# A change to a kernel

A Trainium2 kernel in raw Bass. Each change is traced through the code before it is run; then its result is given, and at the end why.

## The inputs

From the reference program:

~~~python
D_MODEL = 1024
BATCH = 1
SEQ = 256
DEPTH = 1
NORM_EPS = 1e-6
D_FF = 2816
ATTN_HEAD_DIM = 64
ATTN_HEADS_PER_GROUP = 4
ATTN_GROUPS = ((128, 1), (512, 4), (2048, 16))
N_ATTN_GROUPS = 3
ATTN_WIDTH = N_ATTN_GROUPS * ATTN_HEADS_PER_GROUP * ATTN_HEAD_DIM
ATTN_OUT_WIDTH = ATTN_HEADS_PER_GROUP * ATTN_HEAD_DIM
ROPE_THETA = 500000.0
ROPE_DIM = ATTN_HEAD_DIM // 4
RWKV_HEAD_DIM = 64
RWKV_WIDTH = D_MODEL
RWKV_HEADS = RWKV_WIDTH // RWKV_HEAD_DIM
DECAY_LORA = 64
ICLR_LORA = 64
GATE_LORA = 160
RWKV_GN_EPS = 64e-5
RWKV_STREAM = 3 * RWKV_WIDTH + DECAY_LORA + ICLR_LORA + GATE_LORA
IN_COLS = 3 * ATTN_WIDTH + RWKV_STREAM + 2 * D_MODEL
DEPTH_2 = 2
N_A_LAYERS = DEPTH_2 // 2
N_B_LAYERS = DEPTH_2 - N_A_LAYERS
RET_HEADS = 4
RET_QK_DIM = D_MODEL // RET_HEADS
RET_V_DIM = 2 * RET_QK_DIM
RET_CHUNK = 128
RET_ROT_BASE = 10000.0
ATT_HEADS = 8
ATT_HEAD_DIM = D_MODEL // ATT_HEADS
ROPE_DIM_2 = ATT_HEAD_DIM // 4
MOBA_BLOCK = 256
MOBA_TOPK = 3
MOBA_Q_CHUNK = 32
def setup_inputs(seed=0):
    out = dict(first_inputs(seed))
    for name, value in second_inputs(seed + 1).items():
        if name != "x":
            out[name + "_2"] = value
    return out
def setup_inputs(seed=0):
    import zlib
    import numpy as np
    out = dict(_drawn_inputs(seed))
    spreads = {}
    factors = {'gate_bias': 2.723,
     'rwkv_w2': 8.0,
     'kv_norm_2': 8.0,
     'attn_norm_2': 8.0,
     'router_group_b_2': 6.315,
     'router_expert_b_2': 6.409}
    for name, (base, spread) in spreads.items():
        noise = np.random.default_rng([zlib.crc32(name.encode()), seed]).standard_normal(out[name].shape)
        drawn = base * np.exp(spread * noise) if base else spread * noise
        out[name] = jnp.asarray(drawn.astype(out[name].dtype))
    for name, factor in factors.items():
        out[name] = (out[name] * factor).astype(out[name].dtype)
    return out
~~~

## The kernel

This version passes the check below. Parts that the changes do not touch are left out, as marked.

~~~python
from contextlib import ExitStack
import math
import numpy as np
import concourse.bass as bass
from concourse import mybir
F32 = mybir.dt.float32
F32R = mybir.dt.float32r
I32 = mybir.dt.int32
ALU = mybir.AluOpType
ACT = mybir.ActivationFunctionType
AX = mybir.AxisListType
P = 128
T = 256
NT = T // P
# ... lines 15 to 19 left out
RING = 3
# ... lines 21 to 25 left out
GROUPS, PER_GROUP = 4, 4
BLOCKS = GROUPS + 1
UNITS = BLOCKS * PER_GROUP
EXPERT_CHUNKS = 6
DIL_HEADS, DIL_GROUPS, DIL_DH = 4, 3, 64
RW_HEADS, RW_N = 16, 64
# ... lines 32 to 199 left out
for _name, _n in [("dil_swap", P), ("dil_cos", T), ("dil_sin", T), ("dil_mask0", 3 * P), ("dil_mask1", 3 * T),
                  ("near", P), ("off_low", P), ("triangles", 3 * P), ("ident_near", P // 2), (None, 0),
# ... lines 202 to 212 left out
def const_table():
# ... lines 214 to 220 left out
    pos = np.arange(T, dtype=np.float32)
    def rope(inv_freq, dh, half):
        ang = (pos[None, :] * inv_freq[:, None].astype(np.float32)).astype(np.float32)
# ... lines 224 to 237 left out
    ang = (pos[None, :] * inv[:, None]).astype(np.float32)
# ... lines 239 to 246 left out
    def near(a):
        return np.concatenate([a[:64, :64], a[64:, 64:]], 0)
    put("near", np.concatenate([near(up & same), near(up.T & same)], 1))
# ... lines 250 to 252 left out
    put("ident_near", near(np.eye(P)))
# ... lines 254 to 262 left out
class Steps:
    def __init__(self, eng, sem):
        self.eng, self.sem, self.n = eng, sem, 0
    def did(self, ins):
        ins.then_inc(self.sem, 1)
        self.n += 1
    def settle(self):
        self.eng.wait_ge(self.sem, self.n)
def two_blocks(nc, stream, params, consts, x_in, gate_bias, gains, out):
    ctx = ExitStack()
    with ctx:
        def sb(name, *shape):
            return ctx.enter_context(nc.sbuf_tensor(name, [P, *shape], F32))
        def sem(name):
            return ctx.enter_context(nc.semaphore(name))
# ... lines 278 to 291 left out
        ps = ctx.enter_context(nc.psum_tensor("ps", [P, 8, 512], F32))
        wk = [ps[:, b, :] for b in range(4)]
        acc = [ps[:, 4 + b, :] for b in range(4)]
# ... lines 295 to 322 left out
        landed = [sem(f"chunk_landed{s}") for s in range(RING + DEEP)]
        w_high_ready, w_low_ready, tiles_used = sem("w_high_ready"), sem("w_low_ready"), sem("tiles_used")
        x_high_ready, x_low_ready = sem("x_high_ready"), sem("x_low_ready")
        hidden_whole, hidden_high = sem("hidden_whole"), sem("hidden_high")
        first_tables, second_tables = sem("first_tables"), sem("second_tables")
        first_tile, ident_loaded, ones_ready = sem("first_tile"), sem("ident_loaded"), sem("ones_ready")
        x_loaded = [sem(f"x_loaded{t}") for t in range(NT)]
        tables_loaded, gain_loaded, bias_loaded = (sem(n) for n in ("tables_loaded", "gain_loaded", "bias_loaded"))
        acc_done, acc_read = sem("acc_done"), sem("acc_read")
        mid_sum, mid_std, mid_scaled = sem("mid_sum"), sem("mid_std"), sem("mid_scaled")
        norm_sum, norm_std, norm_scaled, norm_turned = (sem(n) for n in (
            "norm_sum", "norm_std", "norm_scaled", "norm_turned"))
        silu_done, hidden_ready = sem("silu_done"), sem("hidden_ready")
        rope_raw, rope_swapped, rope_used, rope_done = (sem(n) for n in (
            "rope_raw", "rope_swapped", "rope_used", "rope_done"))
        scores_ready, scores_read, bias_ready, exp_done, probs_ready, probs_turned, probsT_ready, heads_ready, \
            heads_read = (sem(n) for n in (
                "scores_ready", "scores_read", "bias_ready", "exp_done", "probs_ready", "probs_turned",
                "probsT_ready", "heads_ready", "heads_read"))
        dve_steps, act_steps = sem("dve_steps"), sem("act_steps")
        zeroed = sem("zeroed")
        lora_low, z_high, z_low, merge_high, merge_low, ret_high, ret_low = (sem(n) for n in (
            "lora_low", "z_high", "z_low", "merge_high", "merge_low", "ret_high", "ret_low"))
        z_copied, z_shifted = sem("z_copied"), sem("z_shifted")
        lora_act, lora_done, lora_by_act, lora_by_dve, lora_keys = (sem(n) for n in (
            "lora_act", "lora_done", "lora_by_act", "lora_by_dve", "lora_keys"))
        kk_squared, kk_summed, kk_root, kk_inverse, kk_spread, kk_done = (sem(n) for n in (
            "kk_squared", "kk_summed", "kk_root", "kk_inverse", "kk_spread", "kk_done"))
        cum_done, decays_done, rk_done, rk_summed, bonus_done, keys_decayed, r_done, v_turned, v_tok, bk_turned, \
            bk_tok = (sem(n) for n in (
                "cum_done", "decays_done", "rk_done", "rk_summed", "bonus_done", "keys_decayed", "r_done", "v_turned",
                "v_tok", "bk_turned", "bk_tok"))
        lane_pe = [sem(f"lane_pe{i}") for i in range(4)]
        lane_dve = [sem(f"lane_dve{i}") for i in range(4)]
        lane_act = [sem(f"lane_act{i}") for i in range(4)]
        lane_pool = [sem(f"lane_pool{i}") for i in range(4)]
        y_centred, y_squared, y_var, y_std, y_normed, y_turned, y_affine, z_done = (sem(n) for n in (
            "y_centred", "y_squared", "y_var", "y_std", "y_normed", "y_turned", "y_affine", "z_done"))
        x_scaled, rot_read, rot_done, rs_ready, rs_masked, o_ready, o_summed, o_std, o_normed, ret_y_done, ret_turned \
            = (sem(n) for n in (
                "x_scaled", "rot_read", "rot_done", "rs_ready", "rs_masked", "o_ready", "o_summed", "o_std",
                "o_normed", "ret_y_done", "ret_turned"))
        turned_by_act, turned_by_dve, routed, group_known, ranked, slots_ready, overflow_known, moe_tables = (
            sem(n) for n in ("turned_by_act", "turned_by_dve", "routed", "group_known", "ranked", "slots_ready",
                             "overflow_known", "moe_tables"))
        route_shifted, route_exp, route_diff, route_exp2, combine_ready, combine_turned, weights_ready = (
            sem(n) for n in ("route_shifted", "route_exp", "route_diff", "route_exp2", "combine_ready",
                             "combine_turned", "weights_ready"))
        gathered, picked_high, picked_low, slots_turned, slots_copied = (sem(n) for n in (
            "gathered", "picked_high", "picked_low", "slots_turned", "slots_copied"))
        expert_silu, expert_hidden, expert_turned, expert_high, expert_low, out_high, out_low, moe_summed = (
# ... lines 374 to 379 stand in the diff
        STAGES = 18
        SIGNALLED = (2, 3, 4, 5, 6, 7, 9, 10, 11, 12, 13, 14, 15, 16, 18)
        BY_DVE, BY_ACT = (2, 3, 5, 6, 7, 11, 13, 15, 16), (4, 5, 6, 9, 10, 12, 14, 18)
        def by_pe(g, st):
            return len(SIGNALLED) * g + sum(n <= st for n in SIGNALLED)
        def by_dve(g, st):
            return len(BY_DVE) * g + min(g, 4) + sum(n <= st for n in BY_DVE) + (st == 18 and g < 4)
        def by_act(g, st):
            return len(BY_ACT) * g + sum(n <= st for n in BY_ACT)
        def solve_order(g):
            everyone = (0, 1, 2, 3)
            if g:
                return [(st, everyone) for st in range(1, STAGES + 1)]
            return [(st, lanes) for lanes in ((0, 1), (2, 3)) for st in range(1, 6)] + \
                [(st, everyone) for st in range(6, STAGES + 1)]
        class Att:
            def __init__(self, base, heads, groups, dh, scale, mask, q, k, v, outT):
# ... lines 397 to 420 left out
        both = slice(0, 3 * P)
# ... lines 422 to 447 left out
        near, dT_, dd_, LO = ([l[:, at:at + n] for l in lane] for at, n in ((0, P), (0, 64), (64, 64), (P, P)))
# ... lines 449 to 457 left out
        zT = pairs(1)
        gate_a, gate_r, gbias, merged = (A(i) for i in (8, 9, 4, 5))
        head_ones = con_("head_ones")
        ret_q, ret_k = pairs(0), pairs(1)
        ret_v, ret_g, ret_y = (A(i, 2).rearrange("p (t n) -> p t n", t=NT) for i in (2, 4, 6))
        ret_sT = A(8)[:, 0:4 * 384].rearrange("p (h n) -> p h n", h=RET_HEADS)
        ret_tmp = A(9).rearrange("p (a f t) -> p a f t", a=4, f=2)
        ret_ss, ret_std = small[:, 130:138], small[:, 138:146]
        route_sil, route_hid = A(10)[:, 0:512], A(10)[:, 512:1024]
        moe_gain, moe_table = A(9)[:, 0:D], A(9)[:, D:D + MOE_TABLE]
        tri, iota, all_ones = (moe_table[:, n * P:n * P + P] for n in range(3))
        xT = pairs(8)
        ones = A(7)[:, 0:2 * P]
        scratch = A(7)[:, 0:256]
        last_toks = A(7)[:, 256:256 + T]
        outs_high, outs_low = (t[:, 4:8, :].rearrange("p k t -> p (k t)") for t in (x_high, x_low))
        slots = A(6)[:, 0:NT * BLOCKS * P].rearrange("p (t b n) -> p t b n", t=NT, b=BLOCKS)
# ... lines 475 to 480 stand in the diff
        LAST = UNITS - 1
        def turned_hidden(t, u):
            at = 8 + 4 * (BLOCKS % 2) if u == LAST else 0
            return t[:, at:at + 2, :].rearrange("p k t -> p (k t)")
        def toks_of(b):
            return x_low[:, b, :] if b in (2, 3) else x_high[:, 2 + b % 4, :]
        gain_row = A(0)[:, 0:D]
        @block.sync
        def _(sp):
            first = START["moe0"] // RING
            for tok in range(NT):
                sp.dma_start(x[:, tok, :], x_in[tok * P:tok * P + P, :]).then_inc(x_loaded[tok], 16)
            sp.dma_start(con[:, 0:KEPT], consts[:, 0:KEPT]).then_inc(ident_loaded, 16)
            sp.dma_start(ring[:, 0, 0:TW], stream[0][:, 0:TW]).then_inc(first_tile, 16)
            sp.dma_start(par[:, :], params).then_inc(tables_loaded, 16)
            sp.dma_start(ring[:, 0, TW:CH], stream[0][:, TW:CH]).then_inc(landed[0], 16)
            for s in range(1, RING):
                sp.dma_start(ring[:, s, :], stream[s]).then_inc(landed[s], 16)
            sp.dma_start(con[:, KEPT:FIRST_END], consts[:, KEPT:FIRST_END]).then_inc(first_tables, 16)
            with sp.Fori(1, first) as i:
# ... lines 501 to 508 left out
            def experts(l):
                c0, s0 = START[f"moe{l}"], STORED[f"moe{l}"]
                for n, (u, part) in enumerate(ORDER):
# ... lines 512 to 516 left out
                    if u < GROUPS * PER_GROUP:
                        fetch(c0 + n, stream[s0 + EXPERT_CHUNKS * u + part])
                    else:
                        if (u, part) == (GROUPS * PER_GROUP, 0):
                            sp.wait_ge(overflow_known, l + 1)
                            group = sp.value_load(overflow_group[0:1, l:l + 1], min_val=0, max_val=GROUPS - 1)
                        at = s0 + EXPERT_CHUNKS * (u - GROUPS * PER_GROUP) + part
                        fetch(c0 + n, stream[bass.ds(group * (EXPERT_CHUNKS * PER_GROUP) + at, 1), :, :]
                              .rearrange("a p n -> p (a n)"))
            for c in range(RING * first, START["moe0"]):
# ... lines 527 to 537 left out
        def _(pool):
# ... lines 539 to 553 left out
            assert narrow * 12 == 2 * START["dil_v"]
            with pool.Fori(1, narrow) as i:
                for t in range(12):
                    low(t, i)
            for t in range(narrow * 12, narrow * 12 + 12):
                low(t)
            with pool.Fori(narrow + 1, before_solve) as i:
                for t in range(12):
                    low(t, i)
            for g in range(8):
                for st, lanes in solve_order(g):
                    if st != 2:
                        continue
                    for i in lanes:
                        pool.wait_ge(lane_dve[i], by_dve(g, 2))
                        nc.gpsimd.tensor_tensor(tT_[i], dT_[i], con_("ident_near"), ALU.add).then_inc(lane_pool[i], 1)
            with pool.Fori(before_solve, end // 12) as i:
                for t in range(12):
# ... lines 572 to 580 stand in the diff
                pe.wait_ge(w_low_ready, t + 1 if turn is None else turn * 12 + (t + 1))
            def project(t, dst, x0=0, turn=None, signal=True, rows=slice(0, P), k_tiles=KT, at=0, arriving=None):
                wait_tile(t, turn)
                for k in range(k_tiles):
                    if arriving is not None:
                        pe.wait_ge(x_high_ready, arriving + k + 1)
                    w = slice(at + k * P, at + k * P + P)
                    for n, (wp, xp) in enumerate(((w_high, x_high), (w_low, x_high), (w_high, x_low))):
                        if arriving is not None and n == 2:
                            pe.wait_ge(x_low_ready, arriving + k + 1)
                        mm = pe.matmul(dst, wp[rows, t % AHEAD, w], xp[rows, x0 + k, :],
                                       start=(k == 0 and n == 0), stop=(k == k_tiles - 1 and n == 2))
                if signal:
                    mm.then_inc(tiles_used, 1)
                return mm
            def project_pair(t, bank, x0=0, turn=None, arriving=None):
                project(t, bank[:, 0:T], x0, turn, arriving=arriving)
                project(t + 1, bank[:, T:2 * T], x0, turn)
            def project2(c, bank, x0=0, turn=None, arriving=None):
                project_pair(2 * c, bank, x0, turn, arriving)
            def add_rows(t, high, low, first, last, use, width=D, turn=None, toks=range(NT)):
                wait_tile(t, turn)
                for tok in toks:
                    ts = slice(tok * P, tok * P + P)
                    for n, (xp, wp) in enumerate(((high, w_high), (high, w_low), (low, w_high))):
                        for half in range(2):
                            b = 2 * tok + half
                            n0, n1 = half * 512, min(half * 512 + 512, width)
                            if first and n == 0 and use:
                                pe.wait_ge(acc_read, 4 * (use - 1) + b + 1)
                            mm = pe.matmul(acc[b][:, 0:n1 - n0], xp[:, ts], wp[:, t % AHEAD, n0:n1],
                                           start=(first and n == 0), stop=(last and n == 2))
# ... lines 613 to 651 left out
            def gated_block(name, groups, before_down=None):
# ... lines 653 to 656 left out
                def down(c, q, g, first=False, last=False, turn=None):
                    pe.wait_ge(hidden_ready, g0 + g + 1 if turn is None else turn * 2 + (g0 + g + 1))
                    for toks in ((0,), (1,)) if last else ((0, 1),):
                        for f in range(2):
                            add_rows(2 * c + f, hid_high[:, q, f, :], hid_low[:, q, f, :], first and f == 0,
# ... lines 662 to 666 left out
                down(c0 + 4, 0, 0, first=True)
# ... lines 668 to 696 left out
            def s_mix_in():
# ... lines 698 to 707 left out
                for r in range(4):
# ... lines 709 to 713 left out
                    for f in range(2):
                        w = slice((2 * r + f) * P, (2 * r + f) * P + P)
                        for n, (wp, xp) in enumerate(((w_high, x_high), (w_high, x_low), (w_low, x_high))):
                            for bank, rows in ((wb, slice(0, 64)), (ab, slice(64, 128))):
# ... lines 718 to 721 left out
                for r in range(4):
# ... lines 723 to 725 left out
                    for f in range(2):
                        w = slice((2 * r + f) * P, (2 * r + f) * P + P)
                        for rows, t, xt in ((slice(0, P), t_g, LORA_TILE + 1), (slice(0, P), t_g2, LORA_TILE + 2)):
# ... lines 729 to 837 left out
            def s_rwkv_solve():
                def unit(g, i):
                    h = 4 * (g % 4) + i
                    p, q, c = h // 2, h % 2, g // 4
                    return p, slice(64 * q, 64 * q + 64), c, slice(c * P, c * P + P), slice(64 * h, 64 * h + 64)
# ... lines 843 to 1039 left out
                accumulate("ret_out", START["ret_out"], 8, KT,
                           between={0: lows(1), 4: lows(2), 5: turn_two(2), 8: lows(3), 12: lows(4)}, by_token=2)
            def s_moe(l):
                name = f"moe{l}"
                t0 = 2 * START[name]
                gate_bank, up_bank = wk[0], wk[1]
                route_w = par_(f"route_w{l}", KT * ROUTE)
                norm(name)
                pe.wait_ge(acc_read, 4 * ACC[name])
                for k in range(KT):
                    if k % 2 == 0:
                        pe.wait_ge((turned_by_act, turned_by_dve)[k // 2 % 2], 2 * l + k // 4 + 1)
                    for tok in range(NT):
                        for s in (0, 64):
                            mm = pe.matmul(acc[tok][s:s + 64, 0:ROUTE], xT[:, k, tok * P + s:tok * P + s + 64],
                                           route_w[:, k * ROUTE:k * ROUTE + ROUTE], start=(k == 0), stop=(k == KT - 1))
                mm.then_inc(routed, 1)
                busy(3, acc[3])
# ... lines 1058 to 1071 stand in the diff
                            mm = pe.matmul(bank[:, k * P:k * P + P], xn[:, tok, at:at + P], slots[:, tok, b, :],
                                           start=(tok == 0), stop=(tok == NT - 1))
                    mm.then_inc(gathered, 1)
                def expand(bank, u, at, part):
                    t = t0 + at + part
                    high, low = picked(x_high, u // PER_GROUP), picked(x_low, u // PER_GROUP)
                    wait_tile(t)
                    for n in range(2):
                        k = slice((2 * part + n) * P, (2 * part + n) * P + P)
                        w = slice(n * D_EXPERT, n * D_EXPERT + D_EXPERT)
                        pe.matmul(bank, high[:, k], w_high[:, t % AHEAD, w], start=(part == 0 and n == 0), stop=False)
                        pe.matmul(bank, high[:, k], w_low[:, t % AHEAD, w], start=False, stop=False)
                        mm = pe.matmul(bank, low[:, k], w_high[:, t % AHEAD, w], start=False, stop=(part == 3 and n == 1))
                    mm.then_inc(tiles_used, 1)
                def gate(u, parts):
                    if 0 in parts:
                        b = u // PER_GROUP
                        pe.wait_ge(picked_low, 2 * (BLOCKS * l + b) + (2 if u else 1))
                        pe.wait_ge(expert_silu, UNITS * l + u)
                    for part in parts:
                        if u == 0 and part == 2:
                            pe.wait_ge(picked_low, 2 * BLOCKS * l + 2)
# ... lines 1094 to 1102 left out
                def down(u, parts):
                    b, j = u // PER_GROUP, u % PER_GROUP
                    if 0 in parts:
                        pe.wait_ge(expert_low, UNITS * l + u + 1)
                        if j == 0:
                            pe.wait_ge(out_low, 2 * (BLOCKS * l + b))
                    high, low = turned_hidden(x_high, u), turned_hidden(x_low, u)
                    for part in parts:
                        t = t0 + DOWN_AT[u] + part
                        f = slice(part * P, part * P + P)
                        wait_tile(t)
                        for n, (hp, wp) in enumerate(((high, w_high), (high, w_low), (low, w_high))):
                            for half in range(2):
                                cols = slice(half * 512, half * 512 + 512)
# ... lines 1117 to 1120 left out
                def down_by_half(u):
                    pe.wait_ge(expert_low, UNITS * l + u + 1)
                    high, low = turned_hidden(x_high, u), turned_hidden(x_low, u)
                    for half in range(2):
                        cols = slice(half * 512, half * 512 + 512)
                        for part in range(4):
                            t = t0 + DOWN_AT[u] + part
                            f = slice(part * P, part * P + P)
# ... lines 1129 to 1136 left out
                def scatter(b):
                    if b == 0:
                        pe.wait_ge(slots_copied, 4 * l + 3)
                        pe.wait_ge(weights_ready, l + 1)
                    if b == BLOCKS - 1:
                        pe.wait_ge(slots_copied, 4 * l + 4)
                    toks = toks_of(b)
                    for half in range(2):
                        cols = slice(half * 512, half * 512 + 512)
                        pe.wait_ge(out_low, 2 * (BLOCKS * l + b) + half + 1)
                        for tok in range(NT):
                            n = 2 * tok + half
                            pe.matmul(acc[n], toks[:, tok * P:tok * P + P], outs_high[:, cols],
                                      start=(b == 0), stop=False)
                            mm = pe.matmul(acc[n], toks[:, tok * P:tok * P + P], outs_low[:, cols],
                                           start=False, stop=(b == BLOCKS - 1))
                            if b == BLOCKS - 1:
                                mm.then_inc(acc_done if n < 3 else moe_summed, 1)
# ... lines 1155 to 1161 stand in the diff
                mm.then_inc(slots_turned, 1)
                up(0, range(3))
                pe.wait_ge(combine_ready, l + 1)
                for b in range(BLOCKS):
                    for tok in range(NT):
                        for s in (0, 64):
                            mm = pe.matmul(acc[3][s:s + 64, b * PER_GROUP:(b + 1) * PER_GROUP], slots[:, tok, b, s:s + 64],
                                           combine[:, tok, :], start=(tok == 0), stop=(tok == NT - 1))
                mm.then_inc(combine_turned, 1)
                up(0, [3])
                for u in range(1, LAST):
                    b, j = u // PER_GROUP, u % PER_GROUP
                    gate(u, [0, 1])
                    turn(u - 1)
                    gate(u, [2, 3])
                    down(u - 1, [0])
                    if j in (2, 3) and b + 1 < BLOCKS:
                        gather(b + 1, j - 2, up_bank)
                    down(u - 1, [1, 2, 3])
                    if j in (2, 3) and b + 1 < BLOCKS:
                        pe.wait_ge(picked_low, 2 * (BLOCKS * l + b + 1) + j - 1)
# ... lines 1183 to 1195 left out
                scatter(BLOCKS - 1)
# ... lines 1197 to 1288 left out
        def _(act):
# ... lines 1290 to 1480 left out
            def s_rwkv_solve():
                for g in range(8):
                    for st, lanes in solve_order(g):
                        if st not in BY_ACT:
                            continue
                        for i in lanes:
# ... lines 1487 to 1493 left out
                            if st == 4:
                                act.wait_ge(lane_pool[i], g + 1)
                                ins = nc.scalar.activation(near[i], acc[i][:, 256:384], ACT.Copy)
                            elif st == 5:
                                ins = nc.scalar.activation(near[i], a[:, 0:P], ACT.Copy)
# ... lines 1499 to 1606 left out
            def moe_constants(l):
                act.dma_start(moe_gain, gains[2 + l:3 + l, :].broadcast_to((P, D))).then_inc(moe_tables, 16)
                act.dma_start(moe_table, consts[:, NCONST:NCONST + MOE_TABLE]).then_inc(moe_tables, 16)
            def s_moe(l):
# ... lines 1611 to 1619 left out
                e4, e1 = scratch[:, 100:108], scratch[:, 150:152]
                nc.scalar.activation(e4, e4, ACT.Exp).then_inc(route_exp, 1)
                def pick(b, half, bank):
                    act.wait_ge(gathered, 2 * (BLOCKS * l + b) + half + 1)
# ... lines 1624 to 1631 left out
                def copy_out(b):
                    if b < BLOCKS - 1:
                        used(t0 + DOWN_AT[PER_GROUP * b + 3] + 4)
                    for half in range(2):
                        if b == BLOCKS - 1:
# ... lines 1637 to 1646 left out
                nc.scalar.activation(e1, e1, ACT.Exp).then_inc(route_exp2, 1)
# ... lines 1648 to 1653 left out
                for u in range(1, UNITS):
# ... lines 1655 to 1658 left out
                    if j in (2, 3) and b + 1 < BLOCKS:
# ... lines 1660 to 1663 left out
                    if u == 2 * PER_GROUP:
                        act.wait_ge(slots_copied, 4 * l + 3)
                        nc.scalar.activation(toks_of(BLOCKS - 1), last_toks, ACT.Copy).then_inc(slots_copied, 1)
# ... lines 1667 to 1669 left out
                copy_out(BLOCKS - 1)
                used(t0 + 2 * EXPERT_CHUNKS * UNITS)
            def s_moba():
# ... lines 1673 to 1680 left out
                def exps(h):
                    act.wait_ge(bias_ready, u0 + h + 1)
                    s, bias, total = prob[:, h % 4, both], pair_of(150, h), pair_of(154, h)
                    nc.scalar.activation(s[:, 0:P], s[:, 0:P], ACT.Exp, bias=bias[:, 0:1], scale=MOBA_DH ** -0.5,
                                         accum_out=total[:, 0:1])
                    nc.scalar.activation(s[:, P:3 * P], s[:, P:3 * P], ACT.Exp, bias=bias[:, 1:2], scale=MOBA_DH ** -0.5,
                                         accum_out=total[:, 1:2]).then_inc(exp_done, 1)
# ... lines 1688 to 1734 left out
        def _(dve):
            own = Steps(dve, dve_steps)
            nc.vector.memset(small[:, 9:10], 64e-5)
            for n in range(4):
                nc.vector.memset(small[:, 12 + n:13 + n], 4.0 - n)
                nc.vector.memset(small[:, 200 + n:201 + n], float(n))
            nc.vector.memset(small[:, 8:9], EPS).then_inc(zeroed, 1)
            nc.vector.memset(ones, 1.0).then_inc(ones_ready, 1)
            def norm(name, gain=None):
                n = NORM[name]
                for tok in range(NT):
                    dve.wait_ge(norm_std, NT * n + tok + 1)
                    own.did(nc.vector.reciprocal(rstd[:, tok:tok + 1], std[:, tok:tok + 1]))
                    own.settle()
# ... lines 1749 to 1768 left out
            def add_to_x(name, last_chunk, scale, gain=None):
                for b in range(4):
                    wait_acc(name, last_chunk, b)
                    part = x[:, b // 2, b % 2 * 512:b % 2 * 512 + 512]
                    nc.vector.scalar_tensor_tensor(out=part, in0=acc[b], scalar=scale, in1=part, op0=ALU.mult,
                                                   op1=ALU.add).then_inc(acc_read, 1)
# ... lines 1775 to 1802 left out
            def rope_one(name, m, dst, cos, sin):
# ... lines 1804 to 1809 left out
                own.did(nc.vector.tensor_tensor(d, r, cs, ALU.mult))
# ... lines 1811 to 1813 left out
                own.settle()
                dve.wait_ge(rope_used, base + m + 1)
                nc.vector.tensor_tensor(d, d, tmp, ALU.add).then_inc(rope_done, 1)
# ... lines 1817 to 1829 left out
            def shift(s, bank, outs, mus, rows=P):
                dve.wait_ge(z_copied, s + 1)
                for f, mu in enumerate(mus):
                    ins = nc.vector.scalar_tensor_tensor(
                        out=outs[f], in0=bank[0:rows, f * T:f * T + T], scalar=mu_left[0:rows, mu:mu + 1],
                        in1=zprev[0:rows, (s + 1) % 2, f, :], op0=ALU.mult, op1=ALU.add)
# ... lines 1836 to 1843 left out
            def receptance(j):
# ... lines 1845 to 1851 left out
                for f in range(2):
                    p = 2 * j + f
                    ins = nc.vector.scalar_tensor_tensor(
# ... lines 1855 to 1858 left out
                keys, four = K8[:, 2 * j:2 * j + 2, :], slice(4 * j, 4 * j + 4)
# ... lines 1860 to 1862 left out
            def s_mix_in():
                a, t0 = dil, 2 * START["lora_qk"]
                TT, STT, TS = nc.vector.tensor_tensor, nc.vector.scalar_tensor_tensor, nc.vector.tensor_scalar
                def op(ins):
                    own.did(ins)
                    own.settle()
# ... lines 1869 to 1871 left out
                TS(mu_left, par_("mu", 27), -1.0, 1.0, ALU.mult, ALU.add)
                TS(ka_left, par_("rwkv_k_a"), -1.0, 1.0, ALU.mult, ALU.add)
                nc.vector.memset(zprev[:, :, :, 0:1], 0.0).then_inc(zeroed, 1)
                op(nc.vector.memset(A(3), 1.0))
                own.did(nc.vector.memset(by_chunk(3)[:, :, 0:1], 0.0))
                shift(0, acc[0], [zlora[:, 0, :], zlora[:, 1, :]], [24, 25])
                shift(1, acc[1], [zlora[:, 2, :]], [26])
                def lora_split():
# ... lines 1880 to 1882 left out
                    ins = TT(x_low[:, LORA_TILE:LORA_TILE + 3, :], zlora, high.bitcast(F32), ALU.subtract)
# ... lines 1884 to 1893 left out
                own.settle()
                dve.wait_ge(lora_by_act, 4)
                C = by_chunk(2)
                op(nc.vector.tensor_tensor_scan(A(2), A(3), A(2), 0.0, ALU.mult, ALU.add))
# ... lines 1898 to 1901 left out
                op(TT(endf, last, midc[:, :, 0], ALU.subtract))
                op(TT(endf, endf, midc[:, :, 1], ALU.add))
                TT(C, C, mid.unsqueeze(2).broadcast_to((P, 2 * PAIRS, P)), ALU.subtract).then_inc(cum_done, 1)
# ... lines 1905 to 1909 left out
                def masked(u):
# ... lines 1911 to 1916 left out
                    TT(s, wkf[:, 0:w], con_(a.mask[i]), ALU.add).then_inc(scores_read, 1)
                    dve.wait_ge(scores_read, u + 1)
                    op(nc.vector.tensor_reduce(row_max(u), s, AX.X, ALU.max))
                    TS(row_bias(u), row_max(u), -a.scale, None, ALU.mult).then_inc(bias_ready, 1)
                def normalised(u):
# ... lines 1922 to 1925 left out
                    TS(s, s, row_rsum(u), None, ALU.mult).then_inc(probs_ready, 1)
                def evacuate(u):
# ... lines 1928 to 1932 left out
                    TT(a.outT(x_low, h, i), bank, a.outT(x_high, h, i).bitcast(F32), ALU.subtract).then_inc(heads_read, 1)
# ... lines 1934 to 1937 left out
                def widen(j):
                    wide = kk_wide.rearrange("p (h n) -> p h n", n=RW_N)
                    nc.vector.tensor_copy(wide, kk_inv[:, 8 * j:8 * j + 8].unsqueeze(2).broadcast_to((P, 8, RW_N)))                        .then_inc(kk_inverse, 1)
                def inverse():
                    dve.wait_ge(kk_root, 1)
                    op(TS(kk_inv, kk_inv, 1e-12, None, ALU.max))
                    op(nc.vector.reciprocal(kk_inv, kk_inv))
                    widen(0)
                def keys(j):
                    dve.wait_ge(kk_spread, j + 1)
                    for f in range(2):
                        p = 2 * j + f
                        own.did(STT(out=kk_part[:, f, :], in0=K8[:, p, :], scalar=par_("rwkv_k_k")[:, p:p + 1],
# ... lines 1951 to 1954 left out
                    own.settle()
                    n = slice(4 * j, 4 * j + 4)
                    k4 = kk_part.rearrange("p f (c t) -> p (f c) t", c=2)
                    STT(out=AR[:, n, 0, 1:P], in0=k4[:, :, 1:P], scalar=-1.0, in1=by_chunk(2)[:, n, 0:P - 1],
                        op0=ALU.mult, op1=ALU.mult)
                    STT(out=AR[:, n, 0, 0], in0=k4[:, :, 0], scalar=-1.0, in1=startf[:, n], op0=ALU.mult, op1=ALU.mult)
                    own.did(TT(part(A8, j), kk_part, part(A8, j), ALU.mult))
                    TT(chunks(1, j), chunks(1, j), AR[:, n, 1, :], ALU.mult)
                    own.settle()
                    TT(part(A8, j), part(A8, j), part(E2, j), ALU.mult).then_inc(kk_done, 1)
# ... lines 1965 to 1998 left out
            def s_rwkv_solve():
                dve.wait_ge(r_done, 3)
                at = CONST["near"][0]
                near_low = con[:, at:at + 2 * P]
                for g in range(8):
                    for st, lanes in solve_order(g):
                        if st not in BY_DVE and not (st == 18 and g < 4):
                            continue
                        for i in lanes:
# ... lines 2008 to 2012 left out
                            if st == 2:
                                ins = nc.vector.tensor_tensor(near_LO[i], b[:, 0:256], near_low, ALU.mult)
                            elif st == 3:
                                if g == 0:
                                    nc.vector.memset(tT_whole[i], 0.0)
                                ins = nc.vector.tensor_tensor(KA_KR_BR[i], a[:, 0:384], con_("triangles"), ALU.mult)
                            elif st in (5, 6):
                                if st == 5:
                                    dve.wait_ge(lane_pool[i], g + 1)
                                ins = nc.vector.tensor_tensor(tT_[i], tT_[i], b[:, 0:64], ALU.add)
                            elif st == 7:
                                for s in (0, 64):
                                    ins = nc.vector.tensor_tensor(tT_whole[i][s:s + 64, s:s + 64], tT_[i][s:s + 64, :],
                                                                  b[s:s + 64, 0:64], ALU.add)
                            elif st == 11:
                                ins = nc.vector.tensor_copy(Ul[i], b[:, 0:64])
                            elif st in (13, 15, 16):
                                ins = nc.vector.tensor_tensor(Ul[i], Ul[i], b[:, 0:64], ALU.add)
                            else:
                                rows = slice(64 * (h % 2), 64 * (h % 2) + 64)
# ... lines 2033 to 2035 left out
            def s_mix_out():
                def op(ins):
                    own.did(ins)
                    own.settle()
# ... lines 2040 to 2043 left out
                op(nc.vector.tensor_reduce(gsum, Y, AX.X, ALU.add))
# ... lines 2045 to 2047 left out
                nc.vector.tensor_reduce(gvar, A(0).rearrange("p (h n) -> p h n", n=RW_N), AX.X, ALU.add)\
# ... lines 2049 to 2053 left out
                def biased(n, name, gate):
                    for b in range(4):
                        wait_acc(name, START[name] + 3, b)
                        at = b // 2 * D + b % 2 * 512
                        nc.vector.tensor_tensor(gate[:, at:at + 512], acc[b],
                                                gbias[:, n * D + b % 2 * 512:n * D + b % 2 * 512 + 512], ALU.add)\
# ... lines 2060 to 2062 left out
                op(nc.vector.tensor_tensor(A(1), A(1), A(11), ALU.add))
# ... lines 2064 to 2078 left out
                for b in range(4):
                    wait_acc("rwkv_out", START["rwkv_out"] + 3, b)
                    at = slice(b * 512, b * 512 + 512)
                    own.did(nc.vector.tensor_tensor(acc[b], acc[b], gate_r[:, at], ALU.mult))
                    own.settle()
                    nc.vector.tensor_tensor(merged[:, at], acc[b], merged[:, at], ALU.add).then_inc(acc_read, 1)
# ... lines 2085 to 2093 left out
            def s_ret():
                dve.wait_ge(mid_std, 1)
                own.did(nc.vector.reciprocal(rstd, std))
                own.settle()
                dve.wait_ge(norm_sum, NT * (NORM["ret"] + 1))
                own.did(nc.vector.tensor_tensor(ss_ret, ss_ret, rstd, ALU.mult))
                own.settle()
                nc.vector.tensor_tensor(ss_ret, ss_ret, rstd, ALU.mult).then_inc(mid_scaled, 1)
                dve.wait_ge(norm_std, NT * (NORM["ret"] + 1))
                own.did(nc.vector.reciprocal(ss_ret, std))
                own.settle()
                own.did(nc.vector.tensor_tensor(rstd, rstd, ss_ret, ALU.mult))
                own.settle()
# ... lines 2107 to 2115 left out
                for m in range(8):
# ... lines 2117 to 2125 left out
                    nc.vector.tensor_tensor(dst[:, 1, :], s_[:, 0, :], c_[:, 1, :], ALU.add).then_inc(rot_done, 1)
# ... lines 2127 to 2131 left out
                def normed(h):
                    dve.wait_ge(o_std, h + 1)
                    own.did(nc.vector.reciprocal(ret_std[:, NT * h:NT * h + NT], ret_std[:, NT * h:NT * h + NT]))
                    own.settle()
                    for tok in range(NT):
                        u = NT * h + tok
                        at = slice(h * RET_DV, (h + 1) * RET_DV)
                        nc.vector.tensor_scalar(ret_y[:, tok, at], wk[2 * (h % 2) + tok], ret_std[:, u:u + 1], None,
                                                ALU.mult).then_inc(o_normed, 1)
                def gated(n):
                    dve.wait_ge(acc_read, 4 * ACC[f"ret_g{n}"] + 4)
                    dve.wait_ge(o_normed, 2 * NT * n + 2 * NT)
                    at = slice(n * D, n * D + D)
# ... lines 2145 to 2183 left out
            def s_moe(l):
# ... lines 2185 to 2187 left out
                dve.wait_ge(moe_tables, 32 * (l + 1))
                norm(name, moe_gain)
                for bank in (1, 3):
                    dve.wait_ge(norm_turned, KT * TURN[name] + 2 * bank + 2)
                    nc.vector.tensor_copy(xT[:, 2 * bank:2 * bank + 2, :], wk[bank].rearrange("p (k t) -> p k t", k=2))\
                        .then_inc(turned_by_dve, 1)
                dve.wait_ge(w_low_ready, t0)
                low_next[0] = t0
                def op(ins):
                    own.did(ins)
                    own.settle()
                def take(at, *shape):
                    flat = scratch[:, at:at + int(np.prod(shape))]
                    names = "abc"[:len(shape)]
                    return flat.rearrange(f"p ({' '.join(names)}) -> p {' '.join(names)}", **dict(zip(names, shape)))
                def wide(t, n):
                    return t.unsqueeze(2).broadcast_to((P, NT, n))
# ... lines 2205 to 2214 stand in the diff
                    op(nc.vector.tensor_reduce(best, src, AX.X, ALU.max))
                    for tok in range(NT):
                        own.did(STT(out=score[:, tok, :], in0=src[:, tok, :], scalar=best[:, tok:tok + 1], in1=ramp,
                                    op0=ALU.is_equal, op1=ALU.mult))
                    own.settle()
                    op(nc.vector.tensor_reduce(total, score, AX.X, ALU.max))
                    return TT(onehot, score, wide(total, 4), ALU.is_equal)
                dve.wait_ge(routed, l + 1)
                op(TT(logits, ps[:, 4:6, 0:ROUTE],
                      par_(f"route_b{l}", ROUTE).unsqueeze(1).broadcast_to((P, NT, ROUTE)), ALU.add))
                first_max(logits[:, :, 0:4], first_group, top).then_inc(group_known, 1)
                TT(prob4, logits[:, :, 0:4], wide(top, 4), ALU.subtract).then_inc(route_shifted, 1)
                low_to(t0 + 1)
                dve.wait_ge(ranked, l + 1)
                dve.wait_ge(group_known, l + 1)
                op(TT(score, acc[2][:, 0:8].rearrange("p (t g) -> p t g", t=NT), first_group, ALU.mult))
# ... lines 2231 to 2250 stand in the diff
                pick(0, 1, wk[1])
                low_to(t0 + 4)
                op(TS(over, acc[2][:, 8:12], float(P), None, ALU.is_gt))
# ... lines 2254 to 2261 stand in the diff
                op(first_max(sel, oh1, top))
                op(STT(out=sel2, in0=oh1, scalar=MASKED, in1=sel, op0=ALU.mult, op1=ALU.add))
                low_to(t0 + 1 + AHEAD)
                op(first_max(sel2, oh2, w1))
                TT(e1, w1, top, ALU.subtract).then_inc(route_diff, 1)
                dve.wait_ge(route_exp, l + 1)
                op(nc.vector.tensor_reduce(total, prob4, AX.X, ALU.add))
                op(nc.vector.reciprocal(val, total))
                low_to(t0 + 2 + AHEAD)
                dve.wait_ge(route_exp2, l + 1)
                op(TS(w1, e1, 1.0, None, ALU.add))
                op(nc.vector.reciprocal(w1, w1))
                op(TT(w1, w1, val, ALU.mult))
                low_to(t0 + 3 + AHEAD)
                op(TT(e1, e1, w1, ALU.mult))
                own.did(TT(oh1, oh1, wide(w1, 4), ALU.mult))
                op(TT(oh2, oh2, wide(e1, 4), ALU.mult))
                TT(combine, oh1, oh2, ALU.add).then_inc(combine_ready, 1)
                low_to(t0 + UP_AT[0] + 2 + AHEAD)
                dve.wait_ge(combine_turned, l + 1)
                nc.vector.tensor_copy(scratch[:, 0:BLOCKS * PER_GROUP], acc[3][:, 0:BLOCKS * PER_GROUP])\
                    .then_inc(weights_ready, 1)
                dve.wait_ge(weights_ready, l + 1)
                def hidden(u):
# ... lines 2286 to 2290 left out
                    STT(out=route_hid, in0=wk[1], scalar=block_weights[:, b, j:j + 1], in1=route_sil, op0=ALU.mult,
                        op1=ALU.mult).then_inc(expert_hidden, 1)
                def low_turned(u):
                    dve.wait_ge(expert_high, UNITS * l + u + 1)
                    TT(turned_hidden(x_low, u), wk[1], turned_hidden(x_high, u).bitcast(F32), ALU.subtract)\
                        .then_inc(expert_low, 1)
                def low_out(b):
                    for half in range(2):
                        dve.wait_ge(out_high, 2 * (BLOCKS * l + b) + half + 1)
                        cols = slice(half * 512, half * 512 + 512)
                        TT(outs_low[:, cols], wk[2 + half], outs_high[:, cols].bitcast(F32), ALU.subtract)\
                            .then_inc(out_low, 1)
                hidden(0)
                for u in range(1, UNITS):
# ... lines 2305 to 2307 left out
                    if j in (2, 3) and b + 1 < BLOCKS:
# ... lines 2309 to 2317 left out
                low_out(BLOCKS - 1)
                for n, b in enumerate((0, 2, 1, 3)):
# ... lines 2320 to 2324 left out
                    nc.vector.tensor_tensor(part, acc[b], part, ALU.add).then_inc(acc_read, 1)
            def s_moba():
# ... lines 2327 to 2337 left out
                def masked(h):
# ... lines 2339 to 2341 left out
                    s, top = prob[:, h % 4, both], pair_of(158, h)
                    nc.vector.tensor_tensor(s, head_bank(h, "scores")[:, both], mask, ALU.add).then_inc(scores_read, 1)
                    dve.wait_ge(scores_read, u0 + h + 1)
                    own.did(nc.vector.tensor_reduce(top[:, 0:1], s[:, 0:P], AX.X, ALU.max))
                    own.did(nc.vector.tensor_reduce(top[:, 1:2], s[:, P:3 * P], AX.X, ALU.max))
                    own.settle()
                    nc.vector.tensor_scalar(pair_of(150, h), top, -MOBA_DH ** -0.5, None, ALU.mult).then_inc(bias_ready, 1)
                def normalised(h):
                    dve.wait_ge(exp_done, u0 + h + 1)
                    inverse = pair_of(162, h)
                    own.did(nc.vector.reciprocal(inverse, pair_of(154, h)))
                    own.settle()
# ... lines 2354 to 2357 left out
                def evacuate(h):
                    dve.wait_ge(heads_ready, u0 + h + 1)
                    bank = head_bank(h, "out")[:, 0:T]
                    own.did(nc.vector.tensor_copy(x_high[:, h, :], bank))
                    own.settle()
# ... lines 2363 to 2422 left out
~~~

## The check

Each version is built for the chip and then run in the instruction-level simulator with its race detector on. The run must end, and the outputs must be finite and agree with the reference within bounds. A version can fail by a data race, a semaphore race, a deadlock, NaN or inf, wrong values, a read of memory that it has not written, or a refusal by the build. The simulator fills memory that was never written with NaN and refuses most reads of bytes that still belong to an earlier tile. The race detector takes semaphore waits and drains, with what follows from them, as order. Queue order serves between TensorE's matmuls and transposes, except in the row-tile case below; on another engine it does not order a compute instruction's write after an earlier compute instruction's read, whatever the distance. It also counts as data races, when nothing orders them, two engines on one PSUM bank and 32-partition quadrant, reads included; two matmuls from different row tiles of one tiling mode into one bank and quadrant; and two Pool instructions in which different Q7 cores both read or both write the same 16 partitions, the cores being counted from each operand's start partition. A wait on an engine's compute instruction covers its earlier compute instructions. Most reads of SBUF or PSUM bytes last written under another tensor's name are refused, padding included.

## Change 1, to the kernel above

~~~diff
--- before.py
+++ after.py
@@ -374,6 +374,7 @@
             sem(n) for n in ("expert_silu", "expert_hidden", "expert_turned", "expert_high", "expert_low",
                              "out_high", "out_low", "moe_summed"))
         last_half = sem("last_half")
+        ranks_ready, rest_placed = sem("ranks_ready"), sem("rest_placed")
         gate_done, merge_turned = sem("gate_done"), sem("merge_turned")
         stored = [sem(f"stored{t}") for t in range(NT)]
         block = ctx.enter_context(nc.Block())
@@ -475,6 +476,8 @@
         first_group = scratch[:, 110:118].rearrange("p (t g) -> p t g", t=NT)
         combine = scratch[:, 240:248].rearrange("p (t e) -> p t e", t=NT)
         block_weights = scratch[:, 0:BLOCKS * PER_GROUP].rearrange("p (b e) -> p b e", b=BLOCKS)
+        slot_pos = scratch[:, 214:214 + NT]
+        block_of = scratch[:, 220:220 + NT * BLOCKS].rearrange("p (t b) -> p t b", t=NT)
         def picked(t, b):
             at = 8 + 4 * (b % 2)
             return t[:, at:at + 4, :].rearrange("p k t -> p (k t)")
@@ -572,9 +575,19 @@
                     low(t, i)
             for t in range(end // 12 * 12, end):
                 low(t)
+            def place_rest(l):
+                pool.wait_ge(moe_tables, 32 * (l + 1))
+                pool.wait_ge(ranks_ready, l + 1)
+                for b in range(1, BLOCKS):
+                    for tok in range(NT):
+                        ins = nc.gpsimd.tensor_scalar(slots[:, tok, b, :], iota, slot_pos[:, tok:tok + 1],
+                                                      block_of[:, tok, b:b + 1], ALU.is_equal, ALU.mult)
+                    ins.then_inc(rest_placed, 1)
+            place_rest(0)
             pool.wait_ge(w_low_ready, 2 * START["moba_k"])
             for t in range(2 * START["moba_k"], 2 * START["moe1"]):
                 low(t)
+            place_rest(1)
         @block.tensor
         def _(pe):
             def wait_tile(t, turn=None):
@@ -1058,14 +1071,18 @@
                 pe.wait_ge(moe_tables, 32 * (l + 1))
                 pe.wait_ge(group_known, l + 1)
                 first = [first_group[:, tok, :] for tok in range(NT)]
-                pe.matmul(acc[2][:, 8:12], all_ones, first[0], start=True, stop=False)
-                pe.matmul(acc[2][:, 8:12], all_ones, first[1], start=False, stop=True)
-                pe.matmul(acc[2][:, 0:4], tri, first[0], start=True, stop=True)
-                pe.matmul(acc[2][:, 4:8], all_ones, first[0], start=True, stop=False)
-                pe.matmul(acc[2][:, 4:8], tri, first[1], start=False, stop=True).then_inc(ranked, 1)
+                for s in (0, 64):
+                    half = slice(s, s + 64)
+                    pe.matmul(acc[2][half, 8:12], all_ones[:, half], first[0], start=True, stop=False)
+                    pe.matmul(acc[2][half, 8:12], all_ones[:, half], first[1], start=False, stop=True)
+                    pe.matmul(acc[2][half, 0:4], tri[:, half], first[0], start=True, stop=True)
+                    pe.matmul(acc[2][half, 4:8], all_ones[:, half], first[0], start=True, stop=False)
+                    mm = pe.matmul(acc[2][half, 4:8], tri[:, half], first[1], start=False, stop=True)
+                mm.then_inc(ranked, 1)
                 busy(4, acc[3])
                 def gather(b, half, bank):
-                    pe.wait_ge(slots_ready, BLOCKS * l + b + 1)
+                    if b == 0:
+                        pe.wait_ge(slots_ready, l + 1)
                     for k in range(4):
                         for tok in range(NT):
                             at = (4 * half + k) * P
@@ -1155,7 +1172,8 @@
                 gather(0, 0, wk[0])
                 gather(0, 1, wk[1])
                 gate(0, range(4))
-                pe.wait_ge(slots_ready, BLOCKS * (l + 1))
+                pe.wait_ge(rest_placed, (BLOCKS - 1) * (l + 1))
+                pe.wait_ge(overflow_known, l + 1)
                 for b in range(BLOCKS):
                     for tok in range(NT):
                         mm = pe.transpose(accf[:, b * T + tok * P:b * T + tok * P + P], slots[:, tok, b, :], ident)
@@ -2205,10 +2223,9 @@
                 TT, STT, TS = nc.vector.tensor_tensor, nc.vector.scalar_tensor_tensor, nc.vector.tensor_scalar
                 logits = take(40, NT, ROUTE)
                 prob4, score, sel, sel2 = (take(a, NT, 4) for a in (100, 120, 130, 140))
-                e1, top, total, w1, val, rank, pos, near = (scratch[:, a:a + NT] for a in (
-                    150, 152, 154, 156, 158, 212, 214, 216))
+                e1, top, total, w1, val, rank, near = (scratch[:, a:a + NT] for a in (
+                    150, 152, 154, 156, 158, 212, 216))
                 oh1, oh2, parts = take(160, NT, 4), take(170, NT, 4), take(180, NT, 4, 4)
-                block_of = take(220, NT, BLOCKS)
                 over, over_id = scratch[:, 232:236], scratch[:, 236:237]
                 ramp, ids = small[:, 12:16], small[:, 200:204]
                 def first_max(src, onehot, best):
@@ -2231,20 +2248,20 @@
                 op(nc.vector.tensor_reduce(rank, score, AX.X, ALU.add))
                 own.did(TS(block_of[:, :, GROUPS], rank, float(P), None, ALU.is_ge))
                 op(TS(near, rank, float(P), None, ALU.is_lt))
-                own.did(STT(out=pos, in0=block_of[:, :, GROUPS], scalar=-float(P), in1=rank, op0=ALU.mult, op1=ALU.add))
-                op(TT(block_of[:, :, 0:GROUPS], first_group, wide(near, 4), ALU.mult))
-                def place(b):
-                    for tok in range(NT):
-                        ins = TS(slots[:, tok, b, :], iota, pos[:, tok:tok + 1], block_of[:, tok, b:b + 1],
-                                 ALU.is_equal, ALU.mult)
-                    ins.then_inc(slots_ready, 1)
+                own.did(STT(out=slot_pos, in0=block_of[:, :, GROUPS], scalar=-float(P), in1=rank, op0=ALU.mult, op1=ALU.add))
+                own.settle()
+                TT(block_of[:, :, 0:GROUPS], first_group, wide(near, 4), ALU.mult).then_inc(ranks_ready, 1)
+                dve.wait_ge(ranks_ready, l + 1)
                 def pick(b, half, bank):
                     n = 2 * (BLOCKS * l + b) + half + 1
                     dve.wait_ge(picked_high, n)
                     cols = slice(half * 512, half * 512 + 512)
                     TT(picked(x_low, b)[:, cols], bank, picked(x_high, b)[:, cols].bitcast(F32), ALU.subtract)\
                         .then_inc(picked_low, 1)
-                place(0)
+                for tok in range(NT):
+                    ins = TS(slots[:, tok, 0, :], iota, slot_pos[:, tok:tok + 1], block_of[:, tok, 0:1],
+                             ALU.is_equal, ALU.mult)
+                ins.then_inc(slots_ready, 1)
                 low_to(t0 + 2)
                 pick(0, 0, wk[0])
                 low_to(t0 + 3)
@@ -2254,8 +2271,6 @@
                 op(TT(over, over, ids, ALU.mult))
                 op(nc.vector.tensor_reduce(over_id, over, AX.X, ALU.add))
                 nc.vector.tensor_copy(overflow_group[:, l:l + 1], over_id).then_inc(overflow_known, 1)
-                for b in range(1, BLOCKS):
-                    place(b)
                 op(TT(parts, logits[:, :, 4:20].rearrange("p t (g e) -> p t g e", g=4),
                       first_group.unsqueeze(3).broadcast_to((P, NT, 4, 4)), ALU.mult))
                 op(nc.vector.tensor_reduce(sel, parts.rearrange("p t g e -> p t e g"), AX.X, ALU.add))
~~~

### Trace

1. The diff, hunk by hunk.
 - Two semaphores are added, `ranks_ready` and `rest_placed`.
 - `slot_pos` (scratch 214:216) and `block_of` (scratch 220:230) become shared views.
 - Pool gains `place_rest(0)` and `place_rest(1)`: 8 `tensor_scalar` each, writing slots of blocks 1..4, four increments.
 - PE ranking matmuls into `acc[2]` columns 0:12 are split into output partitions 0:64 and 64:128.
 - `gather` waits `slots_ready` at `l + 1`, only for b == 0.
 - The wait before the slot transposes becomes `rest_placed` 4(l+1) plus `overflow_known` l+1.
 - DVE: `pos` becomes `slot_pos`, the last TT signals `ranks_ready`, block 0 is placed inline, and the `place(b)` loop for 1..4 goes.

2. Names and space. `slot_pos` and `block_of` are cut from `scratch = A(7)[:, 0:256]`, defined above them. In DVE `s_moe` neither is assigned any more, so both resolve to the outer views. `near` stays local there. The PE loop variable `half` is a slice in `s_moe`; `gather` takes `half` as a parameter and `scatter` and `down_by_half` bind their own. No SBUF is added. The visible semaphore declarations total about 150, with some lines left out, and two more likely fit.

3. Do scratch ranges collide? `parts` is 180:212, `rank` 212:214, `slot_pos` 214:216, `near` 216:218, `block_of` 220:230, `over` 232:236, `over_id` 236:237, `combine` 240:248. `block_weights` is 0:20, `e4` 100:108, `e1` 150:152. While Pool reads 214:216 and 220:230, the printed DVE and ACT writes in this layer land elsewhere. Disjoint bytes close it.

4. Are the scalars complete when Pool reads them? `block_of[:, :, GROUPS]` is written with `own.did`, followed by `op(TS(near...))`, which settles both. The STT writing `slot_pos` is followed by `own.settle()`. Then `TT(block_of[:, :, 0:GROUPS], ...).then_inc(ranks_ready, 1)` writes columns 0..3 of each token. Pool has `pool.wait_ge(ranks_ready, l + 1)`, so all ten `block_of` values and both `slot_pos` values have landed. DVE reads the same bytes for block 0 after `dve.wait_ge(ranks_ready, l + 1)`. The Trainium skill's warning that DVE DRAIN does not protect a pointer scalar is met by this wait.

5. Who writes `iota` before Pool reads it? ACT issues two DMAs per layer, each adding 16 to `moe_tables`. Pool waits for 32(l+1): 32, then 64. That is the full count for both transfers, as the Trainium skill's DMA page requires. The l = 1 reload of A(9) must follow Pool's l = 0 reads. PE waits `rest_placed` 4 before its slot transposes, and the layer's accumulators depend on those, so the later stages sit behind Pool.

6. Does Pool write `slots` earlier than was safe? The old code wrote blocks 1..4 after `overflow_known`; the new code may write right after `ranks_ready`. Slots are A(6) columns 0:1280, token stride 640. Old block 0 was written at this same point, in the same area but other columns. `ranks_ready` follows DVE's waits on `routed` and `ranked`, so PE work before the ranking is behind it, and DVE's earlier work is too. For l = 1, PE's l = 0 reads in `gather` and `transpose` precede its `routed` increment, which DVE awaits before `ranks_ready` 2. Pool's own l = 0 writes are behind PE's `rest_placed` wait in the same chain. Placement of `xn` is in left-out lines, but `gather(0, ...)` read it while the slot area held block 0, and no printed view places it in A(6). Within the slot array DVE writes b = 0 and Pool b = 1..4, disjoint.

7. Pool instruction legality. Input, output and both scalars are SBUF, fp32, 128 partitions starting at 0; PSUM is not touched. `is_equal` then `mult` is elementwise, each Q7 core staying on its own 16 partitions. The eight instructions write different columns and none reads another's result, so the warning about consecutive Pool instructions has no producer to apply to. The values are small integers and 0/1, exact in fp32. The Trainium skill lists no op restriction here. Sharing the SBUF port with DVE costs time only.

8. `rest_placed` counts. The increment sits on the tok = 1 instruction of each block. b = 1 gives 1, b = 2 gives 2, b = 4 gives 4; layer 1 ends at 8. PE waits 4, then 8. Only Pool increments it. A completed instruction covers earlier ones in the check, so tok = 0 is covered.

9. Can Pool's position deadlock? Pool finishes its `low` calls up to `end`, then `place_rest(0)`, then waits `w_low_ready` 2*START["moba_k"]. The definition of `end` is left out. DVE enters moe0 with `dve.wait_ge(w_low_ready, t0)` and then `low_next[0] = t0`, so tiles from t0 on are DVE's and Pool owes nothing more before `ranks_ready`. For l = 1 Pool lowers up to 2*START["moe1"], exactly the t0 DVE awaits, and only then blocks on `ranks_ready` 2. DVE never waits for `rest_placed`. No cycle appears.

10. Ranking matmuls. For s = 0: `all_ones[:, 0:64]` has K = 128, M = 64; output [64, 4]; moving [128, 4]. For s = 64, `tri[:, 64:128]` fills partitions 64:128, the same rows of the result as before. Bits: the 8:12 group closes before 0:4 starts and 0:4 before 4:8 starts. `start=True` clears only the quadrants written, 0-1 or 2-3. At 4:8 the second matmul immediately follows its first, so it accumulates. Both halves use all rows and differ in column tile, so no row-tile conflict arises. `mm` is the last of s = 64; matmuls complete in program order, so `ranked` covers all ten.

11. Gather waits. `gather(0, 0)` and `gather(0, 1)` wait `slots_ready` 1, then 2 for layer 1; DVE increments once per layer on tok = 1 of block 0. Block 1 is first gathered at u = 2, after PE passed `rest_placed` 4. Block 2 comes at u = 6 and block 4 at u = 14, also behind it. The missing wait for b > 0 is closed by that order.

12. What else did the old wait `BLOCKS * (l + 1)` protect? The transposes go to `accf` columns up to 5*256 = 1280, reaching `acc[2]`. DVE reads `acc[2][:, 8:12]` in `TS(over, ...)`. That `op` precedes `overflow_known`, and PE now has `pe.wait_ge(overflow_known, l + 1)`. The bank 6 read is therefore finished before PE writes there. `pick(0, 1, wk[1])` also precedes that increment. SP's wait on the same semaphore is unchanged.

13. After removal of the loop, DVE proceeds to `parts`, which needs only `logits` and `first_group`. `combine` at 240:248 does not overlap Pool's operands. No settle was lost, since the placements were never in the `own` count.

14. Weighing. No fault was found. The riskiest access is the transposes into `acc[2]` while DVE may read the overflow counts, closed by `pe.wait_ge(overflow_known, l + 1)`. Next comes Pool's earlier write into A(6), closed by `pool.wait_ge(ranks_ready, l + 1)` with DVE's earlier waits. The remaining doubt lies in left-out lines and builder acceptance of the Pool op. The forecast is a pass.

Verdict before the run: it passes the check (chance of passing: 88 in 100).

### Result

The version passed the check. It also gave the right result on a Trainium2 chip.

## Why change 1 passed

A near version failed with a data race:

~~~text
PsumBankConflict: PSUM bank conflict (core 0): PE WRITE(ps) and the earlier DVE READ(ps) both use PSUM bank 6, partitions 0-31, and nothing orders them: the earlier instruction is DVE instruction #797 and engine PE is only synchronized with DVE instructions through #796.
Prior Instruction I-18372 : DVE TensorScalarPtr out=[dt.float32@arena_set+14568:[[24576, 128], [1, 4]]] in=[dt.float32@ps_set+3080:[[4096, 128], [1, 4]], 128] op0=AluOpType.is_gt reverse0=False op1=AluOpType.bypass reverse1=False apply_transpose=False is_tensor_scalar_addr=False is_scalar_tensor_tensor=False is_tensor_tensor_scan=False negate_second_output=False  update:S[dve_steps]++1
[cut]
~~~

From that version to this one:

~~~diff
--- before.py
+++ after.py
@@ -1174,4 +1174,5 @@
                 gate(0, range(4))
                 pe.wait_ge(rest_placed, (BLOCKS - 1) * (l + 1))
+                pe.wait_ge(overflow_known, l + 1)
                 for b in range(BLOCKS):
                     for tok in range(NT):
~~~

The place that could most easily have broken is PSUM bank 6, which is `acc[2]`. DVE reads the overflow counts there with `op(TS(over, acc[2][:, 8:12], float(P), None, ALU.is_gt))`. PE later writes the slot transposes to `accf[:, b * T + tok * P:...]`, and for b = 4 these are columns 1024 to 1279, the first half of the same bank.

Before the change, `pe.wait_ge(slots_ready, BLOCKS * (l + 1))` covered that read, because DVE placed blocks 1 to 4 after it. Now Pool places them as soon as `ranks_ready` arrives, and that increment comes before the read. `rest_placed` therefore says nothing about the read.

`pe.wait_ge(overflow_known, l + 1)` restores the order, since that increment follows the read on DVE and a wait on an engine's compute instruction covers its earlier compute instructions.

The near version lacks only this line. Its message names the DVE `is_gt` read at `ps_set+3080`, which is 6 * 512 + 8, against a PE write in bank 6. It says PE was synchronized only through #796, one instruction short of #797. The check and the Trainium skill's PSUM page both require order between two engines on one bank and quadrant.

The trace in hindsight. The forecast was right. Step 12 decided it: it asked what else the removed `slots_ready` wait protected, found that the transposes reach `acc[2]`, and closed the read of columns 8 to 12 with `overflow_known`. The near version's message confirms that exact hazard.

Steps 6 and 9 rested partly on left-out lines: where `xn` lies and how `end` is defined. The pass settles both for the simulator, together with the builder's acceptance of the Pool instruction. The correct run on a chip adds that the Pool `tensor_scalar` with two pointer scalars works there.

To carry over. When work that signalled a semaphore moves to another engine, list every earlier read or write of the old engine that the old wait covered, PSUM reads included, and check that each is still ordered before the waiting engine's conflicting access: in PSUM, any access to the same bank and quadrant, reads included.
